# A change to a kernel

A Trainium2 kernel in raw Bass. Each change is traced through the code before it is run; then its result is given, and at the end why.

## The inputs

From the reference program:

~~~python
D_MODEL = 1024
BATCH = 1
SEQ = 256
DEPTH = 2
GRID_W = 64
ROPE_THETA = 10000.0
EPS = 1e-6
Q_BLOCK = 128
MLA_HEADS = 8
MLA_Q_LORA = 256
MLA_KV_LORA = 128
MLA_NOPE = 64
MLA_ROPE = 32
MLA_V = 64
MLA_QK = MLA_NOPE + MLA_ROPE
GQA_HEADS = 8
GQA_KV_HEADS = 2
GQA_HEAD_DIM = 64
POOL_WINDOWS = (2, 4, 8, 16)
POOL_GROUPS = 4
POOL_GROUP = 128
POOL_WIDTH = POOL_GROUPS * POOL_GROUP
N_BRANCH = 3
MLA_OUT = MLA_HEADS * MLA_V
GQA_OUT = GQA_HEADS * GQA_HEAD_DIM
D_FF = 2816
CONV_W = 3
IN_SIZES = (MLA_Q_LORA, MLA_KV_LORA, MLA_ROPE,
            GQA_HEADS * GQA_HEAD_DIM, GQA_KV_HEADS * GQA_HEAD_DIM, GQA_KV_HEADS * GQA_HEAD_DIM,
            POOL_WIDTH, N_BRANCH * D_MODEL)
IN_WIDTH = (MLA_Q_LORA + MLA_KV_LORA + MLA_ROPE
            + (GQA_HEADS + 2 * GQA_KV_HEADS) * GQA_HEAD_DIM
            + POOL_WIDTH + N_BRANCH * D_MODEL)
N_MIXERS = 4
HEAD_DIM = 64
N_HEADS = D_MODEL // HEAD_DIM
ROT_DIM = HEAD_DIM // 4
ROPE_THETA_2 = 500000.0
N_HEADS_DIL = 8
def setup_inputs(seed=0):
    out = dict(first_inputs(seed))
    for name, value in second_inputs(seed + 1).items():
        if name != "x":
            out[name + "_2"] = value
    return out
def setup_inputs(seed=0):
    import zlib
    import numpy as np
    out = dict(_drawn_inputs(seed))
    spreads = {}
    factors = {'mla_q_norm_g': 5.753,
     'mla_kv_norm_g': 3.21,
     'mla_q_head_g': 5.183,
     'mla_k_head_g': 4.9,
     'gqa_q_head_g': 5.758,
     'gqa_k_head_g': 5.49,
     'ffn_conv_b': 4.636,
     'g_ple_2': 30.18}
    for name, (base, spread) in spreads.items():
        noise = np.random.default_rng([zlib.crc32(name.encode()), seed]).standard_normal(out[name].shape)
        drawn = base * np.exp(spread * noise) if base else spread * noise
        out[name] = __import__('jax').numpy.asarray(drawn.astype(out[name].dtype))
    for name, factor in factors.items():
        out[name] = (out[name] * factor).astype(out[name].dtype)
    return out
~~~

## The kernel

This version passes the check below. Parts that the changes do not touch are left out, as marked.

~~~python
from contextlib import ExitStack
import numpy as np
import concourse.bass as bass
from concourse import mybir
F32 = mybir.dt.float32
F32R = mybir.dt.float32r
I32 = mybir.dt.int32
ALU = mybir.AluOpType
ACT = mybir.ActivationFunctionType
AXIS_X = mybir.AxisListType.X
P = 128
SEQ = 256
# ... lines 13 to 19 left out
GQA_H, GQA_KV, HD = 8, 2, 64
POOL_WINDOWS = (2, 4, 8, 16)
POOL_G, POOL_W = 4, 512
# ... lines 23 to 32 left out
PANEL = 512
# ... lines 34 to 39 left out
POOL_PAD = max(POOL_WINDOWS) // 2
POOL_LEN = SEQ + 2 * POOL_PAD
# ... lines 42 to 53 left out
def weight_plan():
    plan = []
    c_mla = Q_LORA + KV_LORA + ROPE
    c_gqa = c_mla + (GQA_H + 2 * GQA_KV) * HD
    c_pool = c_gqa + POOL_W
    for l in range(DEPTH):
        plan += [
            ("proj", l, "w_in", D, [(0, c_mla)] + panels_of(c_mla, c_gqa) + [(c_gqa, c_pool)]),
            ("gates_early", l, "w_in", D, panels_of(c_pool, c_pool + PANEL)),
            ("up_q", l, "mla_w_uq", Q_LORA, panels_of(0, MLA_H * MLA_QK)),
            ("up_kv", l, "mla_w_ukv", KV_LORA, panels_of(0, MLA_H * (NOPE + MLA_V))),
            ("gates", l, "w_in", D, panels_of(c_pool + PANEL, c_pool + 3 * D)),
# ... lines 66 to 90 left out
def weight_units():
    units, loads, at = [], [], 0
    for name, layer, source, rows, panels in weight_plan():
        kts = rows // P
        own = []
        for n, panel in enumerate(panels):
            cols = [tuple(panel)] if len(panel) == 2 else [(c, c + P) for c in panel]
            w = sum(c1 - c0 for c0, c1 in cols)
            step = max(1, min(kts, UNIT // w))
            first = [0, 1, 2, 3] if not units and not own else []
            for k0 in first + list(range(len(first), kts, step)):
                nk = 1 if k0 in first else min(step, kts - k0)
                own.append(dict(name=name, layer=layer, source=source, panel=n, cols=cols, w=w, k0=k0, nk=nk))
        if name in BY_HALVES:
            own.sort(key=lambda u: (u["k0"] >= rows // 2 // P, u["panel"], u["k0"]))
# ... lines 106 to 119 left out
    for n, u in enumerate(units):
        size = u["w"] * u["nk"]
# ... lines 122 to 131 left out
for _name, _w in (("attn_g", DK), ("q_lora_g", 2), ("kv_lora_g", 1), ("q_head_g", 1), ("k_head_g", 1),
                  ("pool_scale", POOL_G), ("ffn_g", DK), ("conv_w", 3 * 2 * FT), ("conv_b", 2 * FT)):
# ... lines 134 to 144 left out
for _name, _w in (("ident", P), ("not_below", P), ("ones", P), ("cos_m", TT * ROPE // 2),
                  ("sin_m", TT * ROPE // 2), ("cos_g", TT * HD // 2), ("sin_g", TT * HD // 2),
                  ("inv_freq", DIL_ROT // 2), ("pool_edge", POOL_G * 2 * POOL_PAD), ("sb_neg", 3 * P),
# ... lines 148 to 154 left out
def constants():
# ... lines 156 to 183 left out
    t = np.concatenate([np.arange(POOL_PAD), np.arange(SEQ - POOL_PAD, SEQ)])
    edges = [w / (np.clip(t + w - w // 2, 0, SEQ) - np.clip(t - w // 2, 0, SEQ)) for w in POOL_WINDOWS]
    put("pool_edge", np.tile(np.concatenate(edges), (P, 1)))
    return c
KTS = {p[0]: p[3] // P for p in weight_plan()}
def slot_of(name, layer, panel):
    slots = LAYER_SLOTS[name][layer] if name in LAYER_SLOTS else SLOTS[name]
    return slots[panel % len(slots)]
# ... lines 192 to 198 stand in the diff
LAYER_SLOTS = {"ff_in": ((1,) + 3 * (0, 1, 3, 2) + (0, 1), (1,) + 3 * (2, 1, 3, 0) + (2, 1)), "ple_up": ((3,), (3,)),
               "ff_out": ((2, 1), (0, 2)), "ple_gate": ((2, 1), (0, 2))}
TURNED = {"ffn_up": (0, 0), "ff_in": (2, 0)}
# ... lines 202 to 208 stand in the diff
        return (6, 7, 0, 2)[part]
    if part < 2:
        return {STAGE_PLE[0]: 0, STAGE_PLE[1]: 2}.get(g, 6) + part
    name, l = y_linear(g)
    if g in STAGE_PLE and (t, part) == (1, 2):
# ... lines 214 to 226 left out
class Plan:
# ... lines 228 to 236 left out
        for step in self.steps:
# ... lines 238 to 281 left out
    def first_pass_done(self, n):
        u = self.units[n]
        if u["k0"] + u["nk"] == KTS[u["name"]]:
# ... lines 285 to 304 left out
    def ended_panels(self, units):
        return sorted({self.units[n]["panel"] for n in units
                       if self.units[n]["k0"] + self.units[n]["nk"] == KTS[self.units[n]["name"]]})
# ... lines 308 to 338 left out
    def linear(self, name, l, take=None, keep=0):
        end = self.own_units(name, l)[-1] + 1 - keep
        while self.n_used < end:
            u = self.units[self.n_used]
            self.unit()
            if u["k0"] + u["nk"] == KTS[name]:
# ... lines 345 to 401 left out
    def mixing(self, l):
# ... lines 403 to 435 left out
        gates = self.linear("gates", l, lambda panel: add("take_gates", l, panel + 1))
# ... lines 437 to 497 left out
        for step in added(0, 0) + added(0, 1) + normed(0):
# ... lines 499 to 510 left out
        for step in turns[2]:
# ... lines 512 to 668 left out
        self.eng, self.own, self.n, self.met = eng, own, 0, {}
    def wait_ge(self, sem, value):
        if self.met.get(sem.name, 0) < value:
            self.met[sem.name] = value
            self.eng.wait_ge(sem, value)
# ... lines 674 to 689 left out
class Kernel:
# ... lines 691 to 696 left out
    def sem(self, name):
        if name not in self.sems:
            self.sems[name] = self.ctx.enter_context(self.nc.semaphore(name))
        return self.sems[name]
    def at(self, *step):
        return self.plan.place[step]
# ... lines 703 to 709 left out
    def acc(self, name, panel, l=0):
# ... lines 711 to 727 left out
        self.wh = [sb(f"w_high{i}", UNIT, F32R) for i in range(SPLIT_SLOTS)]
        self.wl = [sb(f"w_low{i}", UNIT, F32R) for i in range(SPLIT_SLOTS)]
        first = by_part(sb("x_parts", 2 * DK * SEQ, F32R))
        self.scr = sb("scratch", 4 * UNIT)
        psum = self.ctx.enter_context(self.nc.psum_tensor("psum", [P, 8 * PANEL], F32))[:, :]
        self.bank = [psum[:, i * PANEL:(i + 1) * PANEL] for i in range(8)]
# ... lines 734 to 736 left out
        self.mix, self.ffn, self.up_sums = [], [], []
# ... lines 738 to 740 left out
                self.ffn.append([by_tile(sb(f"ffn_{i}_{l}", FT * SEQ, F32R, ctx)) for i in ("high", "low")])
# ... lines 742 to 744 left out
        self.features = [[parts[:, :, i, :] for i in range(2)] for parts in self.parts]
# ... lines 746 to 750 left out
                a = [by_tile(sb(f"ff_{i}_{l}", D_FF_2 // P * SEQ, F32R, ctx)) for i in ("high", "low")]
                emb = by_tile(sb(f"ple_turned_{l}", PLE // P * SEQ, F32, ctx))
                e = [by_tile(sb(f"ple_{i}_{l}", 2 * SEQ, F32R, ctx)) for i in ("high", "low")]
# ... lines 754 to 758 left out
            m["gates"] = sb("gates", 3 * TT * D)
# ... lines 760 to 765 left out
            m["gh"] = by_tile(sb("gqa_heads", (GQA_H // 2 + GQA_KV) * SEQ))
# ... lines 767 to 777 left out
            m["pp"] = sb("pool_in", POOL_G * POOL_LEN).rearrange("p (g n) -> p g n", g=POOL_G)
# ... lines 779 to 789 left out
            self.sb_out = [by_tile(sb(f"sb_out_{i}", DK * SEQ, F32R)) for i in ("high", "low")]
# ... lines 791 to 803 left out
            self.dil_out = [by_tile(sb(f"dil_out_{i}", 4 * SEQ, F32R)) for i in ("high", "low")]
# ... lines 805 to 816 left out
        at = DEPTH * N_FIRST_COLS + l * N_SECOND_COLS
# ... lines 818 to 838 left out
    def sync(self, eng):
        q = Queue(eng, None)
        dram, sem = self.dram, self.sem
# ... lines 842 to 847 left out
        for step in self.plan.steps:
# ... lines 849 to 873 left out
            elif kind == "load_rows":
                l, = key
                if l:
                    q.wait_ge(sem("pool_mixed"), self.at("pool_mix", l - 1, POOL_G - 1))
# ... lines 878 to 905 left out
            elif kind == "store":
                panel, = key
                q.wait_ge(sem("x_gated"), self.at("take_gate", DEPTH - 1, panel))
                c = slice(panel * PANEL, (panel + 1) * PANEL)
# ... lines 910 to 921 left out
    def operands(self, u):
        name, l = u["name"], u["layer"]
        if name in ("proj", "gates_early", "gates"):
            return self.features[STAGE_MIX[l]]
        if name == "up_q":
            return self.mix[l]["gqa_out"]
        if name == "up_kv":
# ... lines 929 to 933 left out
        if name == "branch_pool":
            return [a[:, 0:POOL_G, :] for a in self.features[STAGE_MIX[l]]]
        if name == "out":
            return self.mix[l]["mixed"]
        if name == "ffn_up":
            return self.features[STAGE_FFN[l]]
        if name == "ffn_down":
            return self.ffn[l]
        if name in ("sb_in", "sb_values"):
            return self.features[STAGE_SB]
        if name == "sb_out":
            return self.sb_out
        if name in ("dil_qk", "dil_values"):
            return self.features[STAGE_DIL]
        if name == "dil_out":
            return self.dil_out
        if name == "ff_in":
            return self.features[STAGE_FF[l]]
# ... lines 952 to 955 left out
        return self.features[STAGE_PLE[l]]
    def wide_features(self, u):
        return self.parts[{"sb_in": STAGE_SB, "ff_in": STAGE_FF[u["layer"]], "ffn_up": STAGE_FFN[u["layer"] % DEPTH]}[u["name"]]]
    def operand_ready(self, q, u, k, t):
        name, l, sem, at = u["name"], u["layer"], self.sem, self.at
        if name in ("proj", "gates_early", "gates") and l == 0:
            q.wait_ge(sem("arrived_low"), k + 1)
        elif name in ("proj", "gates_early", "gates"):
            q.wait_ge(sem("features_low"), at("turn", STAGE_MIX[l], k // 2))
        elif name in ("up_q", "up_kv"):
            q.wait_ge(sem("lora_low"), at("lora", l, 1 if name == "up_kv" else 0))
        elif name in ("branch_gqa", "branch_mla"):
            q.wait_ge(sem("head_low"), at("head_out", l, (0 if name == "branch_gqa" else GQA_H // 2) + k))
        elif name == "branch_pool":
            q.wait_ge(sem("pool_low"), at("pool_mix", l, k))
# ... lines 971 to 992 left out
    def tensor(self, eng):
        q = Queue(eng, None)
        sem, at, bank = self.sem, self.at, self.bank
        ident, ones, not_below = self.const("ident"), self.const("ones"), self.const("not_below")
        free = {}
        def acquire(*banks):
            for b in banks:
                if b in free:
                    q.wait_ge(*free[b])
        def turn(out, src):
            return eng.transpose(out, src, ident)
        def turn_pairs(src, blocks, rows, banks, taken):
            for n in range(0, blocks, 2):
                b = banks[(n // 2) % len(banks)]
                acquire(b)
                for i in range(2):
                    for t in range(TT):
                        o = i * SEQ + t * P
                        d = turn(bank[b][0:rows, o:o + P], src(n + i, t))
                free[b] = taken(n // 2)
                d.then_inc(sem("pair_turned"), 1)
# ... lines 1014 to 1016 left out
        for step in self.plan.steps:
            kind, key = step[0], step[1:]
            if kind == "mm":
                u = self.units[key[0]]
                w, kts = u["w"], KTS[u["name"]]
                s = slot_of(u["name"], u["layer"], u["panel"])
                acc = self.slot[s]
                blocks = key[1:] or tuple(range(TT))
                high, low = self.operands(u)
                wh, wl = (self.unit_view(a, u).rearrange("p (k n) -> p k n", n=w) for a in (self.wh, self.wl))
                q.wait_ge(sem("w_low"), u["n"] + 1)
                by_feature = (u["name"] in BY_FEATURE or (u["name"] == "proj" and u["panel"] == 3)) and not (
                    u["name"] in TURNED and u["panel"] == 0)
                if u["k0"] == 0 and len(blocks) == TT:
                    acquire(2 * s, 2 * s + 1)
                elif u["k0"] == 0:
                    acquire(2 * s + blocks[0])
                if by_feature and u["name"] in WIDE:
                    parts = self.wide_features(u)
                    for j in range(u["nk"]):
# ... lines 1037 to 1050 stand in the diff
                    k = u["k0"] + j
                    self.operand_ready(q, u, k, blocks[-1])
                    end = k == kts - 1
                    if by_feature:
                        for f in range(w // P):
                            cut = slice(f * P, (f + 1) * P)
                            o = acc[:, f * SEQ:(f + 1) * SEQ]
                            eng.matmul(o, wh[:, j, cut], high[:, k, :], start=k == 0 and f % 2 == 0, stop=False,
                                       skip_group_check=True)
                            eng.matmul(o, wh[:, j, cut], low[:, k, :], start=False, stop=False, skip_group_check=True)
                            d = eng.matmul(o, wl[:, j, cut], high[:, k, :], start=False, stop=end,
                                           skip_group_check=True)
                    else:
                        for t in blocks:
                            cut = slice(t * P, (t + 1) * P)
                            o = acc[:, t * PANEL:t * PANEL + w]
                            eng.matmul(o, high[:, k, cut], wh[:, j, :], start=k == 0, stop=False,
                                       skip_group_check=True)
                            eng.matmul(o, high[:, k, cut], wl[:, j, :], start=False, stop=False,
                                       skip_group_check=True)
                            d = eng.matmul(o, low[:, k, cut], wh[:, j, :], start=False, stop=end,
                                           skip_group_check=True)
# ... lines 1073 to 1084 left out
            elif step in self.turned_panels():
# ... lines 1086 to 1090 left out
                acquire(2 * s, 2 * s + 1)
# ... lines 1092 to 1102 left out
            elif kind == "turn":
# ... lines 1104 to 1106 left out
                acquire(b)
# ... lines 1108 to 1113 left out
            elif kind == "turn_t":
# ... lines 1115 to 1121 left out
                acquire(b)
# ... lines 1123 to 1130 left out
            elif kind == "row":
                q.wait_ge(sem("consts_loaded"), 32)
                acquire(7)
                q.wait_ge(sem("diag_ready"), at("diag", *key))
                for t in range(TT):
                    c = slice(t * P, (t + 1) * P)
# ... lines 1137 to 1139 left out
            elif kind == "lora":
# ... lines 1141 to 1144 left out
                acquire(b)
                for i, k in enumerate((2,) if j else (0, 1)):
                    for t in range(TT):
                        d = turn(bank[b][:, i * SEQ + t * P:i * SEQ + (t + 1) * P], c[:, t, k * P:(k + 1) * P])
                d.then_inc(sem("lora_turned"), 1)
                free[b] = (sem("lora_low"), at(*step))
            elif kind == "g_turn_k":
# ... lines 1152 to 1158 stand in the diff
                flat = self.mix[l]["gqk"].rearrange("p t h d -> p t (h d)")
                q.wait_ge(sem("g_q_rotated"), at("g_rot_q", l))
                turn_pairs(lambda n, t: flat[:, t, n * P:(n + 1) * P], GQA_H // 2, P, (4, 5),
                           lambda n: (sem(("g_q_taken_dve", "g_q_taken_act")[n % 2]), at(*step)))
            elif kind in ("mla_turn_k", "mla_turn_q"):
                l, p = key
# ... lines 1165 to 1167 left out
                acquire(b)
# ... lines 1169 to 1174 left out
            elif kind == "scores":
                l, n = key
                m = self.mix[l]
                if n < GQA_H // 2:
                    q.wait_ge(sem("g_k_taken"), at("g_turn_k", l))
                    q.wait_ge(sem("g_q_taken_dve"), at("g_turn_q", l))
                    q.wait_ge(sem("g_q_taken_act"), at("g_turn_q", l))
                    halves = [slice(HD * i, HD * i + HD) for i in range(2)]
                    qt = [m["gh"][half, n, :] for half in halves]
                    kt = [m["gh"][half, 4 + 2 * n // (GQA_H // GQA_KV), :] for half in halves]
# ... lines 1185 to 1190 left out
                for i in range(2):
                    acquire(4 + i)
# ... lines 1193 to 1197 left out
            elif kind == "p_turn":
                l, n = key
                for i in range(2):
                    prob = self.mix[l]["prob"][n % 2][i]
                    q.wait_ge(sem("p_normed"), 2 * (at("p_norm", l, n) - 1) + i + 1)
                    acquire(6 + i)
# ... lines 1204 to 1209 left out
            elif kind == "av":
# ... lines 1211 to 1213 left out
                for kt in range(TT):
                    for i in range(2):
                        if n < GQA_H // 2:
                            g = 2 * n // (GQA_H // GQA_KV)
                            val = m["gv"][:, kt, HD * g:HD * g + HD]
                        else:
                            val = m["mv"][:, kt, 2 * n - GQA_H + i, :]
                        d = eng.matmul(bank[6][HD * i:HD * i + HD, 0:SEQ], val, m["probt"][i][:, kt * SEQ:(kt + 1) * SEQ],
                                       start=kt == 0, stop=kt == TT - 1, skip_group_check=True)
                d.then_inc(sem("headed"), 1)
# ... lines 1224 to 1234 stand in the diff
                l, i = key
                b, total = 4 + i, by_token(self.merged(l, i // 2))
                q.wait_ge(sem("gated_done"), at("gated", l, 0, i // 2))
                acquire(b)
                for j in range(2):
# ... lines 1240 to 1248 left out
            elif kind == "sb_a":
# ... lines 1250 to 1253 left out
                acquire(2 * b, 2 * b + 1)
                for i in range(2):
                    rows = slice(HD * i, HD * i + HD)
                    eng.matmul(z[:, i, 0:SEQ], self.sb_k[rows, j, 0:P], self.sb_q[rows, j, :], start=True, stop=True,
                               skip_group_check=True)
                    d = eng.matmul(z[:, i, SEQ:NZ], self.sb_k[rows, j, P:SEQ], self.sb_q[rows, j, P:SEQ], start=False,
                                   stop=True, skip_group_check=True)
                d.then_inc(sem("z_ready"), 1)
            elif kind == "sb_c":
# ... lines 1263 to 1266 left out
                for i in range(2):
                    for o, m, r in ((z[:, i, 0:SEQ], not_below, fail[:, i, 0:SEQ]),
                                    (z[:, i, P:SEQ], ones, fail[:, i, SEQ:NZ]),
                                    (z[:, i, SEQ:NZ], not_below, fail[:, i, SEQ:NZ])):
                        d = eng.matmul(o, m, r, start=False, stop=True, skip_group_check=True)
                d.then_inc(sem("later_summed"), 1)
                free[2 * b] = free[2 * b + 1] = (sem("logit_ready"), at(*step))
            elif kind == "sb_d":
# ... lines 1275 to 1278 left out
                acquire(b)
                for i in range(2):
                    h = 2 * j + i
                    o = bank[b][HD * i:HD * i + HD, :]
                    eng.matmul(o[:, 0:SEQ], self.sb_v[:, 0, HD * h:HD * h + HD], w[:, i, 0:SEQ], start=True, stop=True,
                               skip_group_check=True)
                    d = eng.matmul(o[:, P:SEQ], self.sb_v[:, 1, HD * h:HD * h + HD], w[:, i, SEQ:NZ], start=False,
                                   stop=True, skip_group_check=True)
                d.then_inc(sem("sb_headed"), 1)
                free[b] = (sem("sb_low"), at(*step))
            elif kind == "dil_turn":
# ... lines 1290 to 1292 left out
                turn_pairs(lambda i, t: flat[:, t, i * P:(i + 1) * P], 4, P, (6, 7),
                           lambda n: (sem(("dil_taken_dve", "dil_taken_act")[n % 2]), at(*step)))
            elif kind == "dil_scales":
# ... lines 1296 to 1298 left out
                acquire(7)
                for t in range(TT):
                    for b in range(TT):
                        d = eng.matmul(bank[7][:, t:t + 1], order[:, b, t * P:(t + 1) * P], self.stat[:, 4 + b:5 + b],
                                       start=b == 0, stop=b == TT - 1, skip_group_check=True)
                d.then_inc(sem("dil_ordered"), 1)
                free[7] = (sem("dil_scaled"), 1)
            elif kind == "dil_scores":
# ... lines 1307 to 1310 left out
                acquire(0, 1)
                for c, keys, g in self.dil_keys(t):
                    for i in range(2):
                        half = slice(HD * i, HD * i + HD)
                        d = eng.matmul(bank[i][:, c:c + keys.stop - keys.start], self.dil_q[g][half, hp, t * P:(t + 1) * P],
                                       self.dil_k[g][half, hp, keys], start=True, stop=True, skip_group_check=True)
# ... lines 1317 to 1319 left out
            elif kind == "dil_pturn":
                u, = key
                for i, to in enumerate(DIL_BANKS):
                    q.wait_ge(sem("dil_normed"), 2 * (at("dil_norm", u) - 1) + i + 1)
                    acquire(to)
# ... lines 1325 to 1329 left out
            elif kind == "dil_av":
# ... lines 1331 to 1336 left out
                if t == 0:
                    acquire(7)
                blocks = [(0, 0), (0, 1), (1, t), (2, t)]
                for j, (g, kt) in enumerate(blocks):
                    for i in range(2):
                        h, c = 2 * hp + i, (i * len(blocks) + j) * P
                        d = eng.matmul(bank[7][HD * i:HD * i + HD, t * P:(t + 1) * P],
                                       self.dil_v[:, g, kt, HD * h:HD * h + HD], probt[:, c:c + P],
                                       start=j == 0, stop=j == len(blocks) - 1, skip_group_check=True)
# ... lines 1346 to 1348 left out
    def dil_keys(self, t):
        own = slice(t * P, (t + 1) * P)
        return (0, slice(0, SEQ), 0), (SEQ, own, 1), (SEQ + P, own, 2)
# ... lines 1352 to 1355 left out
    def taken_panel(self, step):
        kind, key = step[0], step[1:]
        if kind in ("take_c", "take_gq", "take_gkv", "take_pool"):
            return "proj", ("take_c", "take_gq", "take_gkv", "take_pool").index(kind)
        if kind == "take_gates":
            return ("gates", key[1] - 1) if key[1] else ("gates_early", 0)
# ... lines 1362 to 1373 left out
        return {"take_mq": "up_q", "take_mkv": "up_kv", "conv_join": "ffn_up", "take_ff": "ff_in", "take_up": "ple_up",
                "take_gate": "ple_gate"}[kind], key[1]
    def scalar(self, eng):
        q = Queue(eng, self.sem("act_step"))
        sem, at, bank, act = self.sem, self.at, self.bank, eng.activation
        r = [self.stat[:, 4 + t:5 + t] for t in range(TT)]
        def copy_pair(step, banks, rows, out, n, done, scale=1.0):
            q.wait_ge(sem("pair_turned"), self.plan.pair_end[step] - self.plan.pairs(step) + n + 1)
            b = banks[n % len(banks)]
            act(out[0:rows, 2 * n:2 * n + 2, :], bank[b][0:rows, :].rearrange("p (k s) -> p k s", k=2), ACT.Copy,
                scale=scale).then_inc(sem(done), 1)
        def split_high(out, got, done, scale=1.0):
            act(out, got, ACT.Copy, scale=scale).then_inc(sem(done), 1)
# ... lines 1387 to 1389 left out
        for step in self.plan.steps:
            kind, key = step[0], step[1:]
            if kind == "split":
# ... lines 1393 to 1398 left out
                act(self.unit_view(self.wh, u), raw, ACT.Copy).then_inc(sem("w_high"), 1)
            elif kind == "constants":
                q.wait_ge(sem("consts_loaded"), 32)
            elif kind == "arrive":
                k, = key
                q.wait_ge(sem(f"x_arrived{k // 2}"), 16)
                act(self.features[STAGE_MIX[0]][0][:, k, :], self.arriving[:, k, :], ACT.Copy,
                    scale=self.gain(STAGE_MIX[0])[:, k:k + 1]).then_inc(sem("arrived_high"), 1)
            elif kind == "turn":
# ... lines 1408 to 1410 left out
                for i in range(2):
                    k = 2 * j + i
                    out, got = self.tokens_of(g, self.features[g][0][:, k, :], bank[b][:, i * SEQ:(i + 1) * SEQ])
                    d = act(out, got, ACT.Copy, scale=gain[:, k:k + 1])
                d.then_inc(sem("features_high"), 1)
            elif kind == "turn_t":
# ... lines 1417 to 1420 left out
                for i in range(2):
                    k = 2 * part + i
                    d = act(self.features[g][0][:, k, t * P:(t + 1) * P], bank[b][:, i * P:(i + 1) * P], ACT.Copy,
# ... lines 1424 to 1432 left out
            elif kind == "square":
# ... lines 1434 to 1437 left out
                c = slice(half * PANEL, (half + 1) * PANEL)
# ... lines 1439 to 1447 left out
            elif kind == "take_c":
                l, = key
                self.panel_done(q, "proj", l, 0)
                q.wait_ge(sem("r_ready"), at("rstd", STAGE_MIX[l]))
                a = by_token(self.acc("proj", 0))
# ... lines 1453 to 1455 left out
            elif kind == "take_gq":
                l, = key
                self.panel_done(q, "proj", l, 1)
                a = self.acc("proj", 1).rearrange("p (t h d) -> p t h d", t=TT, d=HD)
# ... lines 1460 to 1462 left out
            elif kind == "take_gkv":
                l, = key
                m, n_k = self.mix[l], GQA_KV * HD
                self.panel_done(q, "proj", l, 2)
                a = by_token(self.acc("proj", 2))
# ... lines 1468 to 1482 left out
            elif kind == "g_turn_q":
                copy_pair(step, (4, 5), P, self.mix[key[0]]["gh"][:, 0:4, :], 1, "g_q_taken_act")
# ... lines 1485 to 1500 left out
            elif kind == "take_mq":
                l, panel = key
                self.panel_done(q, "up_q", l, panel)
                w = min(PANEL, MLA_H * MLA_QK - panel * PANEL)
                flat = self.mix[l]["mq"].rearrange("p t h d -> p t (h d)")
                act(flat[:, :, panel * PANEL:panel * PANEL + w], by_token(self.acc("up_q", panel))[:, :, 0:w],
                    ACT.Copy).then_inc(sem("mq_taken"), 1)
            elif kind == "take_mkv":
                l, panel = key
                m = self.mix[l]
                self.panel_done(q, "up_kv", l, panel)
                a = self.acc("up_kv", panel).rearrange("p (t h d) -> p t h d", t=TT, d=NOPE + MLA_V)
                hs = slice(4 * panel, 4 * panel + 4)
                act(m["mk"][:, :, hs, 0:NOPE], a[:, :, :, 0:NOPE], ACT.Copy)
                act(m["mv"][:, :, hs, :], a[:, :, :, NOPE:], ACT.Copy).then_inc(sem("mkv_taken"), 1)
            elif kind == "p_exp":
# ... lines 1517 to 1520 left out
                for i in range(2):
                    st, prob = self.head_stat(n, i), self.mix[l]["prob"][n % 2][i]
                    q.wait_ge(sem("max_ready"), 2 * (at("scores", l, n) - 1) + i + 1)
                    for t in range(TT):
                        c = slice(t * SEQ, (t + 1) * SEQ)
# ... lines 1526 to 1535 left out
            elif kind == "head_out":
                l, n = key
                q.wait_ge(sem("headed"), at("av", l, n))
                out = self.mix[l]["gqa_out" if n < GQA_H // 2 else "mla_out"][0]
                split_high(out[:, n % 4, :], bank[6][:, 0:SEQ], "head_high")
            elif kind == "gate_sigmoid":
                l, b, i = key
                part = self.gate(l, b, i)
                q.wait_ge(sem("gates_taken"), at("take_gates", l, 5))
# ... lines 1545 to 1552 stand in the diff
                q.wait_ge(sem("merged_turned"), at(*step))
                split_high(self.mix[l]["mixed"][0][:, 2 * i:2 * i + 2, :], by_tile(bank[4 + i]), "merged_high")
            elif kind == "conv_join":
                l, panel = key
                self.panel_done(q, "ffn_up", l, panel)
                if panel >= 3:
                    q.wait_ge(sem("conv_done"), at("conv", l, panel - 2))
                act(self.up_sums[l][panel % 2], self.wide_parts(self.acc("ffn_up", panel))[1], ACT.Copy
# ... lines 1561 to 1583 left out
            elif kind == "ffn_split":
# ... lines 1585 to 1587 left out
                split_high(self.ffn[l][0][:, pair * 4:pair * 4 + w // P, :],
                           by_tile(self.conv_part(pair, 0)[:, 0:w * TT]), "ffn_high")
            elif kind == "take_qk":
# ... lines 1591 to 1593 left out
                act(out, self.wide_parts(self.acc("sb_in", panel))[1], ACT.Copy).then_inc(sem("low_copied"), 1)
            elif kind == "take_v":
                panel, = key
                self.panel_done(q, "sb_values", 0, panel)
                a = by_token(self.acc("sb_values", panel))
# ... lines 1599 to 1621 left out
            elif kind == "sb_d":
                j, = key
                q.wait_ge(sem("sb_headed"), at(*step))
                split_high(self.sb_out[0][:, j, :], bank[6 + j % 2][:, 0:SEQ], "sb_high")
# ... lines 1626 to 1630 left out
            elif kind == "y_square":
# ... lines 1632 to 1636 left out
                act(self.junk[t], by_token(self.acc(name, panel, l))[:, t], ACT.Square,
                    accum_out=self.stat[:, 8 + 2 * panel + t:9 + 2 * panel + t]).then_inc(sem("y_squared"), 1)
            elif kind == "panel_tokens":
                l, = key
                self.panel_done(q, "ffn_up", l, 0)
                act(self.panel_tokens("ffn_up"), self.acc("ffn_up", 0), ACT.Copy).then_inc(sem("panel_taken"), 1)
# ... lines 1643 to 1647 left out
            elif kind == "take_ff" and key[1] == 0:
                l, panel = key
                q.wait_ge(sem("panel_turned"), self.plan.panel_turned("take_ff", l))
                split_high(self.ff[l][0][0][:, 0:4, :], by_tile(self.slot[TURNED["ff_in"][l]]), "ff_high")
            elif kind == "take_ff":
# ... lines 1653 to 1657 left out
                act(by_tile(sq), self.wide_parts(self.acc("ff_in", panel, l))[1], ACT.Copy).then_inc(sem("low_copied"), 1)
            elif kind == "ff_square":
# ... lines 1660 to 1665 left out
                split_high(self.ff[l][0][0][:, ks, :], by_tile(sq), "ff_high")
# ... lines 1667 to 1670 left out
            elif kind == "take_up":
                l, panel = key
                self.panel_done(q, "ple_up", l, panel)
                act(self.ff[l][3][:, :, panel * PANEL:(panel + 1) * PANEL], by_token(self.acc("ple_up", panel, l)), ACT.Copy
                    ).then_inc(sem("up_taken"), 1)
            elif kind == "take_gate":
# ... lines 1677 to 1679 left out
                a = by_token(self.acc("ple_gate", panel, l))
# ... lines 1681 to 1685 left out
            elif kind == "last_gate":
# ... lines 1687 to 1690 left out
                a = by_token(self.acc("ple_gate", 1, l))
# ... lines 1692 to 1694 left out
            elif kind == "take_dv":
                hp, = key
                self.panel_done(q, "dil_values", 0, hp)
                a = by_token(self.acc("dil_values", hp))
# ... lines 1699 to 1744 left out
        at = 128 + 32 * (n % 2) + 16 * i
        return self.stat[:, at:at + 16]
    def gate(self, l, b, panel):
        at = (2 * b + panel) * UNIT
# ... lines 1749 to 1754 left out
        at = (pair % 2) * 2 * UNIT + value * UNIT
# ... lines 1756 to 1763 left out
        at = 2 * (panel % 2) * UNIT
# ... lines 1765 to 1779 left out
        at = value * FT + 4 * pair + 2 * half
# ... lines 1781 to 1783 left out
    def vector(self, eng):
        q = Queue(eng, self.sem("dve_step"))
        sem, at, bank = self.sem, self.at, self.bank
        tt, ts, stt, red = eng.tensor_tensor, eng.tensor_scalar, eng.scalar_tensor_tensor, eng.tensor_reduce
        def copy_pair(step, banks, rows, out, n, done, scale=1.0):
            q.wait_ge(sem("pair_turned"), self.plan.pair_end[step] - self.plan.pairs(step) + n + 1)
            b = banks[n % len(banks)]
            ts(out[0:rows, 2 * n:2 * n + 2, :], bank[b][0:rows, :].rearrange("p (k s) -> p k s", k=2), scale, None,
               ALU.mult).then_inc(sem(done), 1)
        def split_low(out, got, high, done, scale=1.0):
            stt(out, got, scale, high, ALU.mult, ALU.subtract).then_inc(sem(done), 1)
# ... lines 1795 to 1821 left out
        for step in self.plan.steps:
            kind, key = step[0], step[1:]
            if kind == "split_low" or kind == "split" and key[0] not in self.plan.late_low:
                u = self.units[key[0]]
                size = u["w"] * u["nk"]
                raw = self.raw[u["load"] % RAW_SLOTS][:, u["from"]:u["from"] + size]
                q.wait_ge(sem("w_high"), u["n"] + 1)
                tt(self.unit_view(self.wl, u), raw, self.unit_view(self.wh, u), ALU.subtract
# ... lines 1830 to 1832 left out
            elif kind == "arrive":
                k, = key
                high, low = self.features[STAGE_MIX[0]]
                q.wait_ge(sem("arrived_high"), k + 1)
                stt(low[:, k, :], self.arriving[:, k, :], self.gain(STAGE_MIX[0])[:, k:k + 1], high[:, k, :], ALU.mult,
                    ALU.subtract).then_inc(sem("arrived_low"), 1)
            elif kind == "turn":
# ... lines 1840 to 1842 left out
                for i in range(2):
                    k = 2 * j + i
                    low, got = self.tokens_of(g, self.features[g][1][:, k, :], bank[b][:, i * SEQ:(i + 1) * SEQ])
                    high, _ = self.tokens_of(g, self.features[g][0][:, k, :], got)
                    d = stt(low, got, gain[:, k:k + 1], high, ALU.mult, ALU.subtract)
                d.then_inc(sem("features_low"), 1)
            elif kind == "square":
# ... lines 1850 to 1855 left out
                c = slice(half * PANEL, (half + 1) * PANEL)
# ... lines 1857 to 1865 left out
            elif kind == "low_t":
                g, t, part = key
                b, gain = token_bank(g, t, part), self.gain(g)
                high, low = self.features[g]
                c = slice(t * P, (t + 1) * P)
                q.wait_ge(sem("tokens_high"), at("turn_t", g, t, part))
                for i in range(2):
                    k = 2 * part + i
                    d = stt(low[:, k, c], bank[b][:, i * P:(i + 1) * P], gain[:, k:k + 1], high[:, k, c], ALU.mult,
                            ALU.subtract)
                d.then_inc(sem("tokens_low"), 1)
            elif kind == "residual_t":
# ... lines 1878 to 1880 left out
                c = slice(panel * PANEL, (panel + 1) * PANEL)
                a = by_token(self.acc("out", panel))
# ... lines 1883 to 1932 left out
            elif kind == "lora":
# ... lines 1934 to 1936 left out
                high, low = self.mix[l]["gqa_out"]
                q.wait_ge(sem("lora_high"), at(*step))
                for i, k in enumerate((2,) if j else (0, 1)):
                    d = stt(low[:, k, :], bank[6 + j][:, i * SEQ:(i + 1) * SEQ], gain[:, k:k + 1], high[:, k, :],
                            ALU.mult, ALU.subtract)
                d.then_inc(sem("lora_low"), 1)
            elif kind == "take_pool":
                l, = key
                self.panel_done(q, "proj", l, 3)
                q.wait_ge(sem("pads_set"), at("pads", l))
                q.wait_ge(sem("row_ready"), at("row", STAGE_MIX[l]))
                tt(self.mix[l]["pp"][:, :, POOL_PAD:POOL_PAD + SEQ],
                   self.acc("proj", 3).rearrange("p (g s) -> p g s", g=POOL_G), self.row(POOL_G), ALU.mult
                   ).then_inc(sem("pool_taken"), 1)
            elif kind == "g_scale_a":
                l, = key
                q.wait_ge(sem("gkv_taken"), at("take_gkv", l))
                head_scale(self.mix[l]["gqk"], GQA_H + GQA_KV, HD, l, "heads_summed")
            elif kind == "g_scale_b":
                l, = key
                heads, tile = GQA_H + GQA_KV, self.mix[l]["gqk"]
# ... lines 1958 to 1960 left out
            elif kind == "g_rot_k":
                l, = key
                m = self.mix[l]
                rotate(m["gqk"][:, :, GQA_H:, :], GQA_KV, HD, m["tgk"], [m["kd"][:, :, :, u, :] for u in range(2)],
                       "g_k_rotated")
            elif kind == "g_rot_q":
                l, = key
                tile = self.mix[l]["gqk"][:, :, 0:GQA_H, :]
# ... lines 1969 to 1975 stand in the diff
                l, = key
                what = kind[-1]
                place, n = "kq".index(what), TT * MLA_H
                sq = self.scr[:, 2 * UNIT * place:2 * UNIT * place + n * MLA_QK]
                q.wait_ge(sem("m_squared"), 2 * l + place + 1)
                red(self.stat[:, 16 + 48 * place:16 + 48 * place + n].rearrange("p (t h) -> p t h", t=TT),
# ... lines 1982 to 2005 left out
            elif kind == "take_gates":
# ... lines 2007 to 2009 left out
                q.wait_ge(sem("r_ready"), at("rstd", STAGE_MIX[l]))
                b, i = divmod(panel, TT)
                gate, acc = by_token(self.gate(l, b, i)), by_token(self.acc(name, p))
                for t in range(TT):
                    d = ts(gate[:, t], acc[:, t], self.stat[:, 4 + t:5 + t], None, ALU.mult)
# ... lines 2015 to 2035 left out
            elif kind == "head_out":
                l, n = key
                high, low = self.mix[l]["gqa_out" if n < GQA_H // 2 else "mla_out"]
                k = n % 4
                q.wait_ge(sem("head_high"), at(*step))
                split_low(low[:, k, :], bank[6][:, 0:SEQ], high[:, k, :], "head_low")
            elif kind == "pool_mix":
# ... lines 2043 to 2049 stand in the diff
                name, _ = self.taken_panel(step)
                gate, total = (by_token(a) for a in (self.gate(l, b, panel), self.merged(l, panel)))
                acc = by_token(self.acc(name, panel))
                self.panel_done(q, name, l, panel)
                q.wait_ge(sem("gate_ready"), at("gate_sigmoid", l, b, panel))
                for t in range(TT):
                    part = gate[:, t]
                    d = tt(part, part, acc[:, t], ALU.mult)
# ... lines 2058 to 2064 left out
            elif kind == "merge":
                l, i = key
                high, low = self.mix[l]["mixed"]
                ks = slice(2 * i, 2 * i + 2)
                q.wait_ge(sem("merged_high"), at(*step))
                tt(low[:, ks, :], by_tile(bank[4 + i]), high[:, ks, :], ALU.subtract).then_inc(sem("merged_low"), 1)
            elif kind == "residual":
                g, panel = key
                name, _ = self.taken_panel(step)
                c = slice(panel * PANEL, (panel + 1) * PANEL)
                self.panel_done(q, name, self.residual_layer(g), panel)
                a = by_token(self.acc(name, panel))
# ... lines 2077 to 2079 left out
            elif kind == "conv_join":
# ... lines 2081 to 2083 left out
                tt(up, self.wide_parts(self.acc("ffn_up", panel))[0], up, ALU.add).then_inc(sem("joined"), 1)
# ... lines 2085 to 2113 left out
            elif kind == "ffn_split":
                l, pair = key
                w = min(PANEL, D_FF - pair * PANEL)
                ks = slice(pair * 4, pair * 4 + w // P)
                high, low = self.ffn[l]
                q.wait_ge(sem("ffn_high"), at(*step))
                tt(low[:, ks, :], by_tile(self.conv_part(pair, 0)[:, 0:w * TT]), high[:, ks, :], ALU.subtract
                   ).then_inc(sem("ffn_low"), 1)
            elif kind == "take_qk":
                panel, = key
                out = (self.sb_q if panel < 4 else self.sb_k)[:, 2 * (panel % 4):2 * (panel % 4) + 2, :]
                of_high = self.wide_parts(self.acc("sb_in", panel))[0]
# ... lines 2126 to 2150 left out
            elif kind == "sb_d":
                j, = key
                q.wait_ge(sem("sb_high"), at(*step))
                split_low(self.sb_out[1][:, j, :], bank[6 + j % 2][:, 0:SEQ], self.sb_out[0][:, j, :], "sb_low")
# ... lines 2155 to 2163 left out
            elif kind == "y_gain":
                g, t, half = key
                name, l = self.y_of(g)
                c = slice(half * PANEL, (half + 1) * PANEL)
# ... lines 2168 to 2170 left out
                q.step(tt(self.y[:, t, c], by_token(self.acc(name, half, l))[:, t], self.rows[:, c], ALU.mult))
            elif kind == "y_add":
                g, t, half = key
                c = slice(half * PANEL, (half + 1) * PANEL)
# ... lines 2175 to 2178 left out
            elif kind == "ff_tokens":
                l, = key
                a, acc = by_token(self.ff_parts(0)[0]), by_token(self.acc("ff_in", 0, l))
                self.panel_done(q, "ff_in", l, 0)
                q.wait_ge(sem("r_ready"), at("rstd", STAGE_FF[l]))
                for t in range(TT):
                    d = ts(a[:, t], acc[:, t], 0.0, self.stat[:, 4 + t:5 + t], ALU.max, ALU.mult)
# ... lines 2186 to 2189 left out
            elif kind == "take_ff" and key[1] == 0:
                l, panel = key
                high, low = self.ff[l][0]
                q.wait_ge(sem("ff_high"), self.ff_panels(l, 0))
                tt(low[:, 0:4, :], by_tile(self.slot[TURNED["ff_in"][l]]), high[:, 0:4, :], ALU.subtract
# ... lines 2195 to 2205 left out
            elif kind == "ff_square":
# ... lines 2207 to 2209 left out
                high, low = self.ff[l][0]
                tt(low[:, ks, :], by_tile(sq), high[:, ks, :], ALU.subtract).then_inc(sem("ff_low"), 1)
            elif kind == "emb":
                l, = key
                high, low = self.ff[l][2]
                q.wait_ge(sem("emb_high"), at(*step))
                tt(low, self.ff[l][1], high, ALU.subtract).then_inc(sem("emb_low"), 1)
# ... lines 2217 to 2273 left out
            elif kind == "dil_split":
                j, = key
                q.wait_ge(sem("dil_high"), at(*step))
                high, low = (in_order(a[:, j, :]) for a in self.dil_out)
                split_low(low, to_order(bank[7][:, 0:SEQ]), high, "dil_low")
    def wide_parts(self, acc):
        acc = by_part(acc)
# ... lines 2281 to 2283 left out
        before = {"ffn_up": l * up, "sb_in": DEPTH * up + 1, "ff_in": DEPTH * up + 8 + 14 * l}
# ... lines 2285 to 2325 left out
    def gpsimd(self, eng):
        q = Queue(eng, self.sem("pool_step"))
        sem, at = self.sem, self.at
# ... lines 2329 to 2336 left out
        for step in self.plan.steps:
# ... lines 2338 to 2368 left out
            elif kind == "pads":
                l, = key
                pp = self.mix[l]["pp"]
# ... lines 2372 to 2374 left out
                eng.memset(pp[:, :, POOL_PAD + SEQ:], 0.0).then_inc(sem("pads_set"), 1)
# ... lines 2376 to 2393 left out
    def window_sums(self, q, eng, l):
        tt = eng.tensor_tensor
        pp, tmp, pw = self.mix[l]["pp"], self.mix[l]["sums"], POOL_LEN
# ... lines 2397 to 2405 left out
    def window_means(self, q, eng, l):
        tt, ts = eng.tensor_tensor, eng.tensor_scalar
        pp, tmp = self.mix[l]["pp"], self.mix[l]["sums"]
# ... lines 2409 to 2446 left out
    for n, (at, size) in enumerate(loads):
# ... lines 2448 to 2488 left out
~~~

## The check

Each version is built for the chip and then run in the instruction-level simulator with its race detector on. The run must end, and the outputs must be finite and agree with the reference within bounds. A version can fail by a data race, a semaphore race, a deadlock, NaN or inf, wrong values, a read of memory that it has not written, or a refusal by the build. The simulator fills memory that was never written with NaN and refuses most reads of bytes that still belong to an earlier tile.

## Change 1, to the kernel above

~~~diff
--- before.py
+++ after.py
@@ -192,7 +192,7 @@
 STAGE_MIX, STAGE_FFN = (0, 2), (1, 3)
 STAGE_SB, STAGE_DIL = 4, 7
 STAGE_FF, STAGE_PLE = (5, 8), (6, 9)
-SLOTS = {"proj": (0, 1, 2), "gates_early": (1,), "up_q": (0, 1), "up_kv": (0, 1), "gates": (0, 1),
+SLOTS = {"proj": (0, 1, 2), "gates_early": (1,), "up_q": (0, 3), "up_kv": (1, 3), "gates": (0, 1),
          "branch_gqa": (1, 0), "branch_pool": (2, 3), "branch_mla": (1, 0), "out": (1, 0),
          "ffn_up": (2, 1, 3, 2) + 4 * (1, 0, 3, 2) + (1,), "ffn_down": (0, 1), "sb_in": (0, 1, 2), "sb_values": (2,), "sb_out": (2, 0),
          "dil_qk": (0, 1, 2, 0, 2, 1), "dil_values": (2,), "dil_out": (0, 2)}
@@ -202,7 +202,7 @@
 BY_FEATURE = ("ffn_up", "sb_in", "ff_in")
 WIDE = ("ffn_up", "sb_in", "ff_in")
 DIL_BANKS = (3, 6)
-POOL_BANKS = (4, 5, 7, 6)
+POOL_PLACES = ((4, 0), (5, 0), (7, 0), (7, SEQ))
 TURN_BANKS = (4, 5, 4, 5)
 def token_bank(g, t, part):
     if g in STAGE_FFN:
@@ -1037,14 +1037,12 @@
                         k = u["k0"] + j
                         self.operand_ready(q, u, k, blocks[-1])
                         for f in range(w // P):
-                            eng.matmul(acc[:, f * PANEL:(f + 1) * PANEL], wh[:, j, f * P:(f + 1) * P],
+                            cut = slice(f * P, (f + 1) * P)
+                            eng.matmul(acc[:, f * PANEL:(f + 1) * PANEL], wh[:, j, cut],
                                        parts[:, k, :, :].rearrange("p s n -> p (s n)"), start=k == 0, stop=False,
                                        skip_group_check=True)
-                    for j in range(u["nk"]):
-                        k = u["k0"] + j
-                        for f in range(w // P):
-                            d = eng.matmul(acc[:, f * PANEL:f * PANEL + SEQ], wl[:, j, f * P:(f + 1) * P],
-                                           high[:, k, :], start=False, stop=k == kts - 1, skip_group_check=True)
+                            d = eng.matmul(acc[:, f * PANEL:f * PANEL + SEQ], wl[:, j, cut], high[:, k, :],
+                                           start=False, stop=k == kts - 1, skip_group_check=True)
                     d.then_inc(sem("w_used"), 1)
                     continue
                 for j in range(u["nk"]):
@@ -1152,7 +1150,7 @@
                 l, = key
                 kd = self.mix[l]["kd"]
                 q.wait_ge(sem("g_k_rotated"), at("g_rot_k", l))
-                turn_pairs(lambda n, t: kd[:, t, n, :, :], GQA_KV, P, (4,),
+                turn_pairs(lambda n, t: kd[:, t, n, :, :], GQA_KV, P, (6,),
                            lambda n: (sem("g_k_taken"), at(*step)))
             elif kind == "g_turn_q":
                 l, = key
@@ -1224,11 +1222,12 @@
                 free[6] = (sem("head_low"), at("head_out", l, n))
             elif kind == "pool_mix":
                 l, n = key
-                m, b = self.mix[l], POOL_BANKS[n]
+                m, (b, c) = self.mix[l], POOL_PLACES[n]
                 q.wait_ge(sem("rows_loaded"), 32 * (l + 1))
                 q.wait_ge(sem("window_mixed"), at("window_mean", l))
-                acquire(b)
-                eng.matmul(bank[b][:, 0:SEQ], m["pool_w"][:, n, :], m["pp"][:, n, POOL_PAD:POOL_PAD + SEQ], start=True,
+                if c == 0:
+                    acquire(b)
+                eng.matmul(bank[b][:, c:c + SEQ], m["pool_w"][:, n, :], m["pp"][:, n, POOL_PAD:POOL_PAD + SEQ], start=True,
                            stop=True).then_inc(sem("pool_mixed"), 1)
                 free[b] = (sem("pool_low"), at(*step))
             elif kind == "merge":
@@ -1545,8 +1544,9 @@
                 act(part, part, ACT.Sigmoid).then_inc(sem("gate_ready"), 1)
             elif kind == "pool_mix":
                 l, n = key
-                q.wait_ge(sem("pool_mixed"), at(*step))
-                split_high(self.features[STAGE_MIX[l]][0][:, n, :], bank[POOL_BANKS[n]][:, 0:SEQ], "pool_high",
+                q.wait_ge(sem("pool_mixed"), at("pool_mix", l, max(m for m in range(POOL_G) if POOL_PLACES[m][0] == POOL_PLACES[n][0])))
+                b, c = POOL_PLACES[n]
+                split_high(self.features[STAGE_MIX[l]][0][:, n, :], bank[b][:, c:c + SEQ], "pool_high",
                            self.first_col(l, "pool_scale")[:, n:n + 1])
             elif kind == "merge":
                 l, i = key
@@ -1969,7 +1969,7 @@
                 q.wait_ge(sem("g_k_rotated"), at("g_rot_k", l))
                 rotate(tile, GQA_H, HD, self.mix[l]["tgq"], [tile], "g_q_rotated")
             elif kind == "g_turn_k":
-                copy_pair(step, (4,), P, self.mix[key[0]]["gh"][:, 4:6, :], 0, "g_k_taken")
+                copy_pair(step, (6,), P, self.mix[key[0]]["gh"][:, 4:6, :], 0, "g_k_taken")
             elif kind == "g_turn_q":
                 copy_pair(step, (4, 5), P, self.mix[key[0]]["gh"][:, 0:4, :], 0, "g_q_taken_dve")
             elif kind in ("mla_rstd_k", "mla_rstd_q"):
@@ -2043,7 +2043,8 @@
                 l, n = key
                 high, low = self.features[STAGE_MIX[l]]
                 q.wait_ge(sem("pool_high"), at(*step))
-                split_low(low[:, n, :], bank[POOL_BANKS[n]][:, 0:SEQ], high[:, n, :], "pool_low",
+                b, c = POOL_PLACES[n]
+                split_low(low[:, n, :], bank[b][:, c:c + SEQ], high[:, n, :], "pool_low",
                           self.first_col(l, "pool_scale")[:, n:n + 1])
             elif kind == "gated":
                 l, b, panel = key
~~~

### Trace

1. The hunks, in order.
- `SLOTS`: `up_q` goes from (0, 1) to (0, 3), `up_kv` from (0, 1) to (1, 3). A slot s spans banks 2s and 2s+1, so slot 3 is banks 6 and 7.
- `POOL_BANKS` becomes `POOL_PLACES`: groups 0 to 3 sit at bank 4, bank 5, bank 7 columns 0:256, bank 7 columns 256:512.
- Wide matmul: the `wh` loop and the `wl` loop merge into one loop over `j`, `f`.
- TensorE `g_turn_k`: bank 4 becomes bank 6; `free[6]` becomes `g_k_taken`.
- TensorE `pool_mix`: uses (b, c); `acquire(b)` only when `c == 0`.
- ScalarE `pool_mix`: waits `pool_mixed` for the last group in the same bank, reads `c:c + SEQ`.
- VectorE `g_turn_k`: copies from bank 6.
- VectorE `pool_mix`: reads `c:c + SEQ`.

2. Slot indices. `up_q` has 8 × 96 = 768 columns, two panels: slots 0 and 3. `up_kv` has 8 × 128 = 1024 columns, two panels: slots 1 and 3. Is slot 3 overwritten by `up_kv` panel 1 before `take_mq` has read `up_q` panel 1? At `u["k0"] == 0` the matmul step calls `acquire(2 * s, 2 * s + 1)`. The lines that set `free` after a panel and the body of `acc` are left out. `slot_of` reads `SLOTS`, and the printed acquire uses its result, so the printed part follows the new slots.

3. Slot 3 against `lora`. VectorE reads `bank[6 + j]` and TensorE sets `free[b] = (sem("lora_low"), at(*step))`. The acquire of 6 and 7 therefore waits for whichever `lora` steps precede it. If `lora` 1 comes after `up_q` panel 1, its own `acquire(b)` meets the panel's entry. Both directions run through `free`; the plan order is left out.

4. Wide loop. With w = 256, f = 0 writes columns 0:512 of the slot (first bank), f = 1 columns 512:1024 (second bank). At k = 0: `wh` f = 0 with start clears bank one's bits and writes 512 columns; `wl` f = 0 adds to 0:256; `wh` f = 1 starts bank two only. The Trainium skill, "PSUM — Partial Sum Buffer", states that a starting matmul clears bits only in the bank holding its output, so f = 1 leaves f = 0's sum alone. Middle k: all four accumulate. Last k: `stop` is set on `wl`. The `w_low` wait precedes the loop, and `w_used` still rides on the final matmul, with matmuls completing in program order per that page. Only the order of summation moves.

5. `g_turn_k` in bank 6. `blocks = 2`: one trip, n = 0, `acquire(6)`, four transposes at offsets 0, 128, 256, 384, then `free[6] = (g_k_taken, ...)`. VectorE waits `pair_turned` and reads bank 6 with n = 0. Among the later writers of bank 6, slot 3 panels and `p_turn` acquire it; `g_turn_q` now acquires bank 4 against the older entry in `free[4]`. The head of `av` is left out; `scores` waits `g_k_taken` before any `p_turn`. The printed waits cover this bank.

6. TensorE `pool_mix`. n = 0: acquire 4; n = 1: acquire 5; n = 2: acquire 7, write 0:256, `free[7] = pool_low` at n = 2; n = 3: no acquire, write 256:512 with start, `free[7]` becomes `pool_low` at n = 3. Does the second start spoil group 2? It clears bits, not data, and nothing accumulates onto group 2. Is the skipped acquire safe against older readers of bank 7? That needs no other use of bank 7 between n = 2 and n = 3; the plan lines that decide it are left out. The final `free[7]` at n = 3 covers both VectorE reads, which run in queue order.

7. TensorE against readers of bank 7. For n = 2 ScalarE takes max of {2, 3} = 3, so it waits for the matmul of group 3. For n = 0, 1, 3 the value is unchanged. The generator's `m` is local to it. VectorE n = 2 waits `pool_high` at n = 2, which follows that. Deadlock? TensorE n = 3 does not wait on `pool_low`; it would hang only if a `branch_pool` unit needing `pool_low` at k = 2 stood between n = 2 and n = 3, which the printed lines do not show. The write is thus ordered before both readers.

8. ScalarE against VectorE in bank 7. Layer 0, places 1 to 4:
- ScalarE n = 2 reads bank 7, 0:256, then increments `pool_high` to 3.
- VectorE n = 2 waits `pool_high` ≥ 3 and reads bank 7, 0:256, all 128 partitions.
- ScalarE n = 3 needs `pool_mixed` ≥ 4, already met in n = 2, so `Queue.wait_ge` emits nothing. It reads bank 7, 256:512, all 128 partitions.

Does anything order ScalarE n = 3 with VectorE n = 2? The printed ScalarE branch holds one wait only, on `pool_mixed`; it never waits `pool_low`. VectorE n = 2 does not wait for `pool_high` ≥ 4. Before the change these two reads were in banks 7 and 6. Now both are released by the end of ScalarE n = 2 and touch one bank in all four quadrants. The same PSUM page of the Trainium skill states that two engines on one bank × quadrant collide, ScalarE read against VectorE read included, and at disjoint columns too. An unseen ScalarE step between n = 2 and n = 3 could order them only by chance; the printed lines give no such order. This is an unordered PSUM bank conflict, in both layers.

9. Remaining items. `POOL_BANKS` had three uses, all replaced. Widths: 256 + 256 = 512 fp32 columns, one bank exactly. No SBUF growth, no new operand kind, no new semaphore, and the increments of `pool_mixed`, `pool_high` and `pool_low` keep their counts.

10. Weighing. The fault that the printed lines establish is step 8: ScalarE's read for group 3 and VectorE's read for group 2 share bank 7 with no semaphore between them, whatever the schedule. Possible but unshown faults rank below it: a hang in step 7 and an unguarded bank in steps 2, 5 or 6, each resting on omitted plan lines. The values themselves look right, so the version would pass only if the check let a read-against-read bank conflict through. The forecast is a data race in PSUM bank 7 at the first layer's `pool_mix`.

Verdict before the run: it fails with a data race (chance of passing: 36 in 100).

### Result

The version failed with a data race.

~~~text
PsumBankConflict: PSUM bank conflict (core 0): DVE READ(psum) and the earlier Activation READ(psum) both use PSUM bank 7, partitions 0-31, and nothing orders them: the earlier instruction is Activation instruction #149 and engine DVE is only synchronized with Activation instructions through #148.
Prior Instruction I-9773 : ACT Activation out=[dt.float32r@x_parts_set+1536:[[4096, 128], [1, 256]]] in=[dt.float32@psum_set+3840:[[4096, 128], [1, 256]], 0, dt.float32@cols_set+16:[[450, 128], [1, 1]], 0] func=ActivationFunctionType.Copy  update:S[pool_high]++1
Current Instruction I-12606 : DVE TensorScalarPtr wait:S[pool_high]>=3 out=[dt.float32r@x_parts_set+1280:[[4096, 128], [1, 256]]] in=[dt.float32@psum_set+3584:[[4096, 128], [1, 256]], dt.float32@cols_set+15:[[450, 128], [1, 1]], dt.float32r@x_parts_set+1024:[[4096, 128], [1, 256]]] op0=AluOpType.mult reverse0=False op1=AluOpType.subtract reverse1=False apply_transpose=False is_tensor_scalar_addr=False is_scalar_tensor_tensor=True is_tensor_tensor_scan=False negate_second_output=False  update:S[pool_low]++1
~~~

## Trying a fix

Step 8 found this. The Prior line's psum 3840 is 7 × 512 + 256, ScalarE's group 3; the Current line's 3584 is 7 × 512, VectorE's group 2, released by pool_high>=3. VectorE must wait for the bank's last ScalarE read.

~~~diff
--- before.py
+++ after.py
@@ -2043,5 +2043,5 @@
                 l, n = key
                 high, low = self.features[STAGE_MIX[l]]
-                q.wait_ge(sem("pool_high"), at(*step))
+                q.wait_ge(sem("pool_high"), at("pool_mix", l, max(m for m in range(POOL_G) if POOL_PLACES[m][0] == POOL_PLACES[n][0])))
                 b, c = POOL_PLACES[n]
                 split_low(low[:, n, :], bank[b][:, c:c + SEQ], high[:, n, :], "pool_low",
~~~

VectorE's group 2 now waits for count 4, so both ScalarE reads of bank 7 end before either VectorE read. ScalarE's group 3 needs no pool_low. The new risk is a cycle through a left-out ScalarE step between groups 2 and 3, but the message puts these reads likely at consecutive instructions #148 and #149. Increment counts and space stay the same. Faults hidden in later use of slot 3 or bank 6 remain the main doubt. Chance of passing: 85 in 100.

The patched version passed the check.

The run confirms that the wait closes the reported pair and that no cycle, race or wrong value appears in the simulator; the patched version was not run on a chip. The patch cures the fault and keeps the whole change. It gives up the overlap of VectorE's group 2 with ScalarE's group 3. "VectorE must wait" is too strong: ScalarE's group 3 could instead wait for group 2's `pool_low`.

## Why change 1 failed

The rule is that two engines may not touch one PSUM bank × quadrant without ordering, even when both only read and the columns are disjoint. The Trainium skill, "PSUM — Partial Sum Buffer", states it. Before the change the same two reads were unordered too, but `POOL_BANKS = (4, 5, 7, 6)` put them in banks 7 and 6.

On a chip the result would be harmed if the two reads overlapped: that page reports `PSUM_COLLISION`, status 1004, and mostly wrong data for colliding readers (not run on a chip).

The trace in hindsight. Step 8 decided it. Step 7 is too narrow in "it would hang only if": ScalarE and VectorE take their steps in order, so any TensorE step between groups 2 and 3 that needs their work from group 2 onward would hang as well, not a `branch_pool` unit alone. Step 10's "whatever the schedule" is too strong: a left-out ScalarE step between groups 2 and 3 that waits for VectorE's group 2 would have ordered the pair, as step 8 itself allowed.

Steps 2, 3, 5, 6 and 7 rested on left-out plan or `free` lines, and step 4 assumed "w = 256". The message settles step 8's doubt about an unseen ScalarE step: "nothing orders them". The patched version keeps every line of the change and alters only VectorE's wait, which the change had left alone, so its run closes steps 2 to 7, the skipped acquire of step 6 and the possible hang of step 7 included, for the simulator only. The failing run's one printed report is for layer 0, so it did not show the conflict "in both layers"; the new wait covers both.

To carry over. When a change packs two results into one PSUM bank, list every pair of accesses to that bank from different engines that share a quadrant, reads against reads at disjoint columns included, and find the semaphore that orders each pair. Ordering the matmul writes before the readers does not order ScalarE's read of one half with VectorE's read of the other.
